# A change to a kernel

A Trainium2 kernel in Tile. Each change is traced through the code before it is run; then its result is given, and at the end why.

## The reference

~~~python
import jax, jax.numpy as jnp
from jax import lax
import numpy as np
D_MODEL = 1024
BATCH = 1
SEQ = 512
DEPTH = 1
CONV_WIDTH = D_MODEL
CONV_K = 3
RET_HEADS = 4
RET_QK_DIM = D_MODEL // RET_HEADS
RET_V_DIM = 2 * RET_QK_DIM
RET_QK = RET_HEADS * RET_QK_DIM
RET_V = RET_HEADS * RET_V_DIM
CHUNK = 128
ROPE_BASE = 10000.0
D_FF = -(-8 * D_MODEL // (3 * 256)) * 256
EPS = 1e-6
IN_SIZES = (CONV_WIDTH, CONV_WIDTH, CONV_WIDTH, RET_QK, RET_QK, RET_V, RET_V, D_MODEL, D_MODEL)
N_IN = sum(IN_SIZES)
kernel_name = "hybrid_shortconv_retention_gated_block"
def rmsnorm(x, g):
    xf = x.astype(jnp.float32)
    y = xf * lax.rsqrt(jnp.mean(xf * xf, axis=-1, keepdims=True) + EPS)
    return (y * g.astype(jnp.float32)).astype(x.dtype)
def rotary(t):
    s, d = t.shape[1], t.shape[-1]
    pos = jnp.arange(s, dtype=jnp.float32)
    freqs = ROPE_BASE ** (-jnp.arange(0, d, 2, dtype=jnp.float32) / d)
    ang = pos[:, None] * freqs[None, :]
    cos = jnp.cos(ang)[None, :, None, :]
    sin = jnp.sin(ang)[None, :, None, :]
    t1, t2 = t[..., : d // 2], t[..., d // 2:]
    return jnp.concatenate([t1 * cos - t2 * sin, t1 * sin + t2 * cos], axis=-1)
def retention_chunkwise(q, k, v, log_gamma, strict):
    b, h, s, dk = q.shape
    dv = v.shape[-1]
    n_chunks = s // CHUNK
    def chunks(t):
        return jnp.moveaxis(t.reshape(b, h, n_chunks, CHUNK, t.shape[-1]), 2, 0)
    idx = jnp.arange(CHUNK, dtype=jnp.float32)
    diff = idx[:, None] - idx[None, :]
    mask = (diff > 0) if strict else (diff >= 0)
    lg = log_gamma[:, None, None]
    intra_decay = jnp.where(mask[None], jnp.exp(jnp.maximum(diff, 0.0)[None] * lg), 0.0)
    xi = jnp.exp((idx + 1.0)[None, :] * log_gamma[:, None])[..., None]
    zeta = jnp.exp((CHUNK - 1.0 - idx)[None, :] * log_gamma[:, None])[..., None]
    chunk_decay = jnp.exp(CHUNK * log_gamma)[:, None, None]
    def step(state, qkv):
        qc, kc, vc = qkv
        scores = jnp.einsum('bhcd,bhmd->bhcm', qc, kc) * intra_decay
        inner = jnp.einsum('bhcm,bhme->bhce', scores, vc)
        cross = jnp.einsum('bhcd,bhde->bhce', qc, state) * xi
        state = chunk_decay * state + jnp.einsum('bhcd,bhce->bhde', kc * zeta, vc)
        return state, inner + cross
    state0 = jnp.zeros((b, h, dk, dv), jnp.float32)
    _, out = lax.scan(step, state0, (chunks(q), chunks(k), chunks(v)))
    return jnp.moveaxis(out, 0, 2).reshape(b, h, s, dv)
def setup_inputs(seed: int = 0) -> dict:
    key = jax.random.key(seed)
    ks = jax.random.split(key, 16)
    f32 = jnp.float32
    def normal(k, shape, scale):
        return jax.random.normal(k, shape, f32) * scale
    def gain(k, shape):
        return 1.0 + 0.05 * jax.random.normal(k, shape, f32)
    base_logit = jnp.log(2.0 ** (5.0 + jnp.arange(RET_HEADS, dtype=f32)) - 1.0)
    return {
        "x": jax.random.normal(ks[0], (BATCH, SEQ, D_MODEL), f32),
        "g_mix": gain(ks[1], (DEPTH, D_MODEL)),
        "w_in": normal(ks[2], (DEPTH, D_MODEL, N_IN), D_MODEL ** -0.5),
        "w_conv": normal(ks[3], (DEPTH, CONV_K, CONV_WIDTH), CONV_K ** -0.5),
        "dec_f": base_logit[None] + 0.01 * jax.random.normal(ks[4], (DEPTH, RET_HEADS), f32),
        "dec_b": base_logit[None] + 0.01 * jax.random.normal(ks[5], (DEPTH, RET_HEADS), f32),
        "g_ret": gain(ks[6], (DEPTH, RET_V)),
        "w_a_out": normal(ks[7], (DEPTH, CONV_WIDTH, D_MODEL), CONV_WIDTH ** -0.5),
        "w_r_out": normal(ks[8], (DEPTH, RET_V, D_MODEL), RET_V ** -0.5),
        "w_o": normal(ks[9], (DEPTH, D_MODEL, D_MODEL), D_MODEL ** -0.5),
        "g_ffn": gain(ks[10], (DEPTH, D_MODEL)),
        "w_ff_gate": normal(ks[11], (DEPTH, D_MODEL, D_FF), D_MODEL ** -0.5),
        "w_ff_up": normal(ks[12], (DEPTH, D_MODEL, D_FF), D_MODEL ** -0.5),
        "w_ff_down": normal(ks[13], (DEPTH, D_FF, D_MODEL), D_FF ** -0.5),
        "g_final": gain(ks[14], (D_MODEL,)),
    }
def reference(x, g_mix, w_in, w_conv, dec_f, dec_b, g_ret, w_a_out, w_r_out, w_o,
              g_ffn, w_ff_gate, w_ff_up, w_ff_down, g_final):
    b, s, _ = x.shape
    dt = x.dtype
    split_points = [int(p) for p in np.cumsum(IN_SIZES)[:-1]]
    for l in range(DEPTH):
        h = rmsnorm(x, g_mix[l])
        proj = h @ w_in[l]
        xc, gb, gc, q, k, v, g_sw, gate_a, gate_r = jnp.split(proj, split_points, axis=-1)
        u = gc * xc
        u_pad = jnp.pad(u, ((0, 0), (CONV_K // 2, CONV_K // 2), (0, 0)))
        conv = u_pad[:, 0:s] * w_conv[l, 0]
        for tap in range(1, CONV_K):
            conv = conv + u_pad[:, tap:tap + s] * w_conv[l, tap]
        y_a = (gb * conv) @ w_a_out[l]
        qf = rotary(q.reshape(b, s, RET_HEADS, RET_QK_DIM).astype(jnp.float32)) * (RET_QK_DIM ** -0.5)
        kf = rotary(k.reshape(b, s, RET_HEADS, RET_QK_DIM).astype(jnp.float32))
        vf = v.reshape(b, s, RET_HEADS, RET_V_DIM).astype(jnp.float32)
        qf, kf, vf = (jnp.transpose(t, (0, 2, 1, 3)) for t in (qf, kf, vf))
        lg_f = jax.nn.log_sigmoid(dec_f[l].astype(jnp.float32))
        lg_b = jax.nn.log_sigmoid(dec_b[l].astype(jnp.float32))
        ret_f = retention_chunkwise(qf, kf, vf, lg_f, strict=False)
        ret_b = jnp.flip(retention_chunkwise(jnp.flip(qf, 2), jnp.flip(kf, 2), jnp.flip(vf, 2),
                                             lg_b, strict=True), 2)
        ret = ret_f + ret_b
        mu = jnp.mean(ret, axis=-1, keepdims=True)
        var = jnp.mean(jnp.square(ret - mu), axis=-1, keepdims=True)
        ret = (ret - mu) * lax.rsqrt(var + EPS)
        ret = jnp.transpose(ret, (0, 2, 1, 3)).reshape(b, s, RET_V) * g_ret[l].astype(jnp.float32)
        y_r = (ret.astype(dt) * jax.nn.silu(g_sw)) @ w_r_out[l]
        merged = jax.nn.sigmoid(gate_a) * y_a + jax.nn.sigmoid(gate_r) * y_r
        x = x + merged @ w_o[l]
        h2 = rmsnorm(x, g_ffn[l])
        x = x + (jax.nn.silu(h2 @ w_ff_gate[l]) * (h2 @ w_ff_up[l])) @ w_ff_down[l]
    return rmsnorm(x, g_final)
_drawn_inputs = setup_inputs
def setup_inputs(seed=0):
    import zlib
    import numpy as np
    out = dict(_drawn_inputs(seed))
    spreads = {}
    factors = {'g_ret': 3.725}
    for name, (base, spread) in spreads.items():
        noise = np.random.default_rng([zlib.crc32(name.encode()), seed]).standard_normal(out[name].shape)
        drawn = base * np.exp(spread * noise) if base else spread * noise
        out[name] = __import__('jax').numpy.asarray(drawn.astype(out[name].dtype))
    for name, factor in factors.items():
        out[name] = (out[name] * factor).astype(out[name].dtype)
    return out
~~~

## The kernel

This version passes the check below. Parts that the changes do not touch are left out, as marked.

~~~python
from contextlib import ExitStack
import numpy as np
import concourse.bacc as bacc
import concourse.bass as bass
import concourse.tile as tile
from concourse import mybir
from concourse._compat import with_exitstack
from concourse.bass_utils import run_bass_kernel_spmd
from concourse.masks import make_identity
F32 = mybir.dt.float32
F32R = mybir.dt.float32r
AF = mybir.ActivationFunctionType
ALU = mybir.AluOpType
P = 128
D = 1024
S = 512
KD = D // P
NB = S // P
HEADS = 4
QK = 256
VD = 512
FF = 2816
NFB = FF // P
EPS = 1e-6
C_XC, C_GB, C_GC, C_Q, C_K, C_V, C_G, C_GA, C_GR = (
    0, 1024, 2048, 3072, 4096, 5120, 7168, 9216, 10240)
O_GMIX, O_GFFN, O_GRET, O_CONV, N_COLS = 0, 8, 16, 32, 56
CH = 2048
QH = CH // 2
NQ = NFB // 2
FF_PARTS = ((0, 3), (3, 4), (7, 4))
WARM = 8
AHEAD = 2
LEAD = 4
EARLY = 3
WIDTH = {"w": 512, "x": 256, "a": 512, "f": 256, "d": 512}
FORMS = ("b11", "t1", "t2", "b21", "t3", "t4", "b22")
NEEDS = {"b11": "b11", "b21": "b21", "t1": "b12", "t2": "b22"}
FIRST_PRODUCTS = ((0, "b11"), (0, "b21"), (1, "b11"), (1, "b21"), (2, "b11"))
def beside(q):
    if q == 0:
        return (2, "b21"), (3, "b11")
    if q < 5:
        return None, ((q + 6) // 2, "b21" if q % 2 else "b11")
    return (q, "b21"), (q + 1, "b11") if q + 1 < NQ else None
def plan():
    out = []
    def a(name, col):
        out.append(("c", name, 0, 8, col, 256))
    def b(name, row, nk, col, nc):
        out.append(("c", name, row, nk, col, nc))
    def quad(c0, c1):
        for name in FORMS:
            for u in (0, 2):
                out.append(("q", ("w", c0, c1), name, u, 2))
    for h in range(EARLY):
        for r in (0, 512):
            b("w_in", r, 4, (C_Q + h * QK, C_K + h * QK), 512)
    for h in range(HEADS):
        quad(C_V + h * VD, C_G + h * VD)
        if h >= EARLY:
            a("w_in", C_Q + h * QK)
            a("w_in", C_K + h * QK)
    for c in (0, 512):
        quad(C_GA + c, C_GR + c)
    for c0, c1 in ((C_XC, C_GC), (C_XC + 256, C_GC + 256), (C_GB, C_GB + 256)):
        for name in FORMS:
            out.append(("q", ("x", c0, c1), name, 0, 4))
    for s in (2, 3):
        for c in (C_XC, C_GC, C_GB):
            a("w_in", c + s * 256)
    for h in range(HEADS):
        for c in (0, 512):
            b("w_r_out", h * VD, 4, c, 512)
    for name in FORMS:
        for u in (0, 2):
            out.append(("q", ("a",), name, u, 2))
    for r in (0, 512):
        for c in (0, 512):
            b("w_o", r, 4, c, 512)
    def f(q, *names):
        for n in names:
            out.append(("q", ("f", q), n, 0, 4))
    for q, name in FIRST_PRODUCTS:
        f(q, name)
    for q0, n in FF_PARTS:
        for q in range(q0, q0 + n):
            between, behind = beside(q)
            f(q, "t1", "t2")
            if between:
                f(*between)
            f(q, "t3")
            if behind:
                f(*behind)
            f(q, "t4", "b22")
        units = [(name, u) for name in FORMS for u in range(0, n, 2)]
        if q0 + n == NQ:
            i = units.index(("b21", 2))
            units[i:i + 3] = units[i + 1:i + 3] + units[i:i + 1]
        for name, u in units:
            out.append(("q", ("d", q0), name, u, min(2, n - u)))
    return out
PLAN = plan()
BLOCKS = [x for x in PLAN if x[0] == "c"]
SUMMED = (("f", 0), ("f", 1))
def loads():
    out = []
    for i, x in enumerate(PLAN):
        if x[0] == "q":
            _, quad, name, u, nk = x
            need = name if quad in SUMMED else NEEDS.get(name)
            if need:
                out.append((i, quad, need, u, nk * WIDTH[quad[0]]))
    return out + [(len(PLAN), quad, "b12", 0, 4 * WIDTH[quad[0]]) for quad in SUMMED]
LOADS = loads()
QUARTERS = [x for x in LOADS if x[2][0] == "b"]
@with_exitstack
def block_kernel(ctx: ExitStack, tc: tile.TileContext, xT, xtok, wpack, wquad, cols, decs, rot, g_ffn, g_final, out):
    nc = tc.nc
    const = ctx.enter_context(tc.tile_pool(name="const", bufs=1))
    big = ctx.enter_context(tc.tile_pool(name="big", bufs=14))
    wpool = ctx.enter_context(tc.tile_pool(name="wpool", bufs=5))
    tmp = ctx.enter_context(tc.tile_pool(name="tmp", bufs=9))
    small = ctx.enter_context(tc.tile_pool(name="small", bufs=4))
    psum = ctx.enter_context(tc.tile_pool(name="psum", bufs=8, space=bass.MemoryType.PSUM))
    misc = ctx.enter_context(tc.tile_pool(name="misc", bufs=2))
    rawp = ctx.enter_context(tc.tile_pool(name="raw", bufs=10))
    dram = ctx.enter_context(tc.tile_pool(name="dram", bufs=1, space=bass.MemoryType.DRAM))
    def misctile(n, name):
        return misc.tile([P, D + 8], F32, tag="misc", name=name)[:, 0:n]
    def bigtile(dt=F32, n=4):
        return big.tile([P, n, 512], dt, tag="big", name="big", padded_shape=[P, 4, 512])
    def t512(dt=F32):
        return tmp.tile([P, 512], dt, tag="t512", name="t512")
    def bank():
        return psum.tile([P, 512], F32, tag="bank", name="bank")
    def split(src, hi, lo, scale=None, round=None):
        if scale is None:
            first = (round or nc.scalar.copy)(hi, src)
            nc.vector.tensor_tensor(out=lo, in0=src, in1=hi.bitcast(F32), op=ALU.subtract)
        else:
            first = nc.scalar.activation(hi, src, AF.Copy, scale=scale)
            nc.vector.scalar_tensor_tensor(
                out=lo, in0=src, scalar=scale, in1=hi.bitcast(F32),
                op0=ALU.mult, op1=ALU.subtract)
        return first
    def transpose(out, src):
        for b in range(4):
            for q in range(4):
                i = src[32 * b:32 * b + 32].rearrange("p j (i q c) -> p j i q c", q=4, c=32)
                o = out[32 * q:32 * q + 32].rearrange("p i (j b c) -> p j i b c", b=4, c=32)
                nc.vector.transpose(o[:, :, :, b, :], i[:, :, :, q, :])
# ... lines 153 to 156 left out
    def unit(inbig=False):
        if inbig:
            t = bigtile(F32R)
            return t[:, 0:2, :].rearrange("p a b -> p (a b)"), t[:, 2:4, :].rearrange("p a b -> p (a b)")
        hi = wpool.tile([P, QH], F32R, tag="whi", name="whi")
        lo = wpool.tile([P, QH], F32R, tag="wlo", name="wlo")
        return hi, lo
    def prefetch_block(pieces, loads, splits, inbig):
        i = block[0]
        block[0] += 1
        st = [rawtile(), rawtile()]
        units = []
        per = max(1, pieces // 2)
        m = QH // per
        for c, (o, n) in enumerate(((0, 512), (512, 512), (QH, QH)) if pieces > 2 else ((0, QH), (QH, QH))):
            if loads:
                loads(c)
            nc.sync.dma_start(st[o // QH][:, o % QH:o % QH + n], wpack[i][:, o:o + n])
        for half in range(2):
            hi, lo = unit(inbig)
            units.append((hi, lo))
            for c in range(per):
                sl = slice(c * m, (c + 1) * m)
                round = None if made else nc.vector.tensor_copy
                made.append(split(st[half][:, sl], hi[:, sl], lo[:, sl], round=round))
                if splits:
                    splits(half * per + c)
        return units
    raws = {}
    wsum = {(quad, f): dram.tile([P, QH], F32, name=f"{f}{quad[0]}{quad[1]}")
            for quad in SUMMED for f in ("t1", "t2", "t3", "t4")}
    def quarter(quad, name, u=0):
        return wquad[next(i for i, x in enumerate(QUARTERS) if x[1:4] == (quad, name, u))]
    steps = [(quad, f, g, add) for group in (
        (("t1", "b11", 0), ("t3", "b22", 0)), (("t1", "b12", 1), ("t3", "b12", 1)),
        (("t2", "t1", 0),), (("t2", "b22", 1),), (("t4", "t2", 0),), (("t4", "b21", 1),))
        for quad in SUMMED for f, g, add in group]
    def sum_step(behind=None):
        if steps:
            quad, f, g, add = steps.pop(0)
            src = wsum[quad, g] if g[0] == "t" else quarter(quad, g)
            with tc.issue_after(behind.ins):
                if add:
                    nc.gpsimd.dma_start(out=wsum[quad, f], in_=src, accum_op=ALU.add, max_dma_last_dim=4 * CH)
                else:
                    nc.gpsimd.dma_start(wsum[quad, f], src)
    def rawtile():
        return rawp.tile([P, QH], F32, tag="raw", name="raw")
    loaded = [0]
    def load_raws(upto):
        while loaded[0] < len(LOADS) and LOADS[loaded[0]][0] <= upto:
            _, quad, name, u, n = LOADS[loaded[0]]
            t = rawtile()
            src = wsum[quad, name] if name[0] == "t" else quarter(quad, name, u)
            nc.sync.dma_start(t[:, 0:n], src[:, 0:n])
            raws[quad, name, u] = t
            loaded[0] += 1
    def prefetch_form(quad, f, u, nk):
        n = nk * WIDTH[quad[0]]
        if quad in SUMMED:
            here, more = f, None
        else:
            here = {"t1": "b11", "t2": "b11", "t4": "b11", "t3": "b12"}.get(f, f)
            more = {"t1": "b12", "t2": "b22", "t4": "b21", "t3": "b22"}.get(f)
        t = raws[quad, here, u][:, 0:n]
        if more:
            nc.vector.tensor_tensor(out=t, in0=t, in1=raws[quad, more, u][:, 0:n], op=ALU.add)
        hi, lo = unit()
        split(t, hi[:, 0:n], lo[:, 0:n])
        return [(hi, lo)]
    def prefetch(pieces=1, loads=None, splits=None):
# ... lines 228 to 233 left out
        if x[0] == "c":
            units = prefetch_block(pieces, loads, splits, x[1] == "w_o" and x[2] == 512 and x[4] == 512)
        else:
            units = prefetch_form(*x[1:])
        ready.append((x, units))
        return True
    def take():
        if not ready:
            prefetch()
        x, units = ready.pop(0)
        while sum(len(u) for _, u in ready) < AHEAD and prefetch():
            pass
        return x, units
    class Chunk:
        def __init__(self):
            x, self.units = take()
            _, _, _, self.nk, _, self.nc = x
        def w(self, k, c0, n):
            per = self.nk // 2
            hi, lo = self.units[k // per]
            o = (k % per) * self.nc + c0
            return hi[:, o:o + n], lo[:, o:o + n]
    def mm3(ps, left, right, first, last):
        (lh, ll), (rh, rl) = left, right
        nc.tensor.matmul(ps, lh, rh, start=first, stop=False)
        nc.tensor.matmul(ps, lh, rl, start=False, stop=False)
        nc.tensor.matmul(ps, ll, rh, start=False, stop=last)
    def act_pair(tiles, k, sl=slice(0, S)):
        hi, lo = tiles
        return hi[k // 4][:, k % 4, sl], lo[k // 4][:, k % 4, sl]
    def feature_major(rhs, evict, block0=0):
        c = Chunk()
        for m in range(2):
            ps = bank()
            for k in range(8):
                mm3(ps, c.w(k, m * P, P), act_pair(rhs, k), k == 0, k == 7)
            evict(block0 + m, ps)
    def token_major(lhs, row0, chunks, evict, before=None):
# ... lines 272 to 283 left out
    def prod(w, x, ps, start, stop=True):
        (wh, wl), (xh, xl) = w, x
        for s in range(2):
            o = ps[:, s * 256:(s + 1) * 256]
            for k in range(4):
                c = slice(k * 256 + s * P, k * 256 + (s + 1) * P)
                for i, (l, r) in enumerate(((wh, xh), (wh, xl), (wl, xh))):
                    nc.tensor.matmul(o, l[:, c], r[:, k], start=start and s == 0 and k == 0 and i == 0,
                                     stop=stop and k == 3 and i == 2, skip_group_check=True)
    def fm_quad(forms, ev11, ev21, ev22, ev12):
        def w():
            return take()[1][0]
        a, d, b = bank(), bank(), bank()
        prod(w(), forms["a11"], a, True)
        p1 = snap(a)
        prod(w(), forms["s1"], d, True)
        prod(w(), forms["s2"], a, False)
        u2 = snap(a)
        prod(w(), forms["a12"], b, True)
        nc.vector.tensor_tensor(out=p1, in0=b, in1=p1, op=ALU.add)
        ev11(p1)
        prod(w(), forms["s3"], a, False)
        u3 = snap(a)
        nc.vector.tensor_tensor(out=u3, in0=d, in1=u3, op=ALU.subtract)
        ev22(u3)
        prod(w(), forms["a22"], a, False)
        ev21(a)
        prod(w(), forms["s4"], d, False)
        nc.vector.tensor_tensor(out=u2, in0=d, in1=u2, op=ALU.subtract)
        ev12(u2)
    def prod_tm(n, lhs, pss, start, stop=False, evict=None, part=None):
        w = []
        for u in part or range(0, n, 2):
# ... lines 317 to 319 left out
            else:
                w.append((u, x))
                if u + 2 < n:
                    continue
                units = w
            for tt in range(2):
                for u0, (wh, wl) in units:
                    for k in range(u0, min(u0 + 2, n)):
                        c = slice((k - u0) * 512, (k - u0 + 1) * 512)
                        xh, xl = lhs(k, slice(tt * P, (tt + 1) * P))
                        for i, (l, r) in enumerate(((xh, wh), (xh, wl), (xl, wh))):
                            nc.tensor.matmul(pss[tt], l, r[:, c], start=start and k == 0 and i == 0,
                                             stop=stop and k == n - 1 and i == 2, skip_group_check=True)
                if evict:
                    evict(tt)
    def snap(ps):
        t = t512()
        nc.scalar.copy(t, ps)
        return t
    def strassen(n, forms, ev11, ev21, ev22, ev12):
        a, d, b = ([bank(), bank()] for _ in range(3))
        prod_tm(n, forms["a11"], a, True)
        p1 = [snap(x) for x in a]
        prod_tm(n, forms["s1"], d, True)
        prod_tm(n, forms["s2"], a, False)
        u2 = [snap(x) for x in a]
        prod_tm(n, forms["a12"], b, True, True)
        for tt in range(2):
            nc.vector.tensor_tensor(out=p1[tt], in0=b[tt], in1=p1[tt], op=ALU.add)
            ev11(tt, p1[tt])
        prod_tm(n, forms["s3"], a, False)
        u3 = [snap(x) for x in a]
        for tt in range(2):
            nc.vector.tensor_tensor(out=u3[tt], in0=d[tt], in1=u3[tt], op=ALU.subtract)
            ev22(tt, u3[tt])
        prod_tm(n, forms["a22"], a, False, True)
        for tt in range(2):
            ev21(tt, a[tt])
        prod_tm(n, forms["s4"], d, False, True)
        for tt in range(2):
            nc.vector.tensor_tensor(out=u2[tt], in0=d[tt], in1=u2[tt], op=ALU.subtract)
            ev12(tt, u2[tt])
    def of(pair, o=0):
        return lambda k, sl: tuple(t[:, k, sl.start + o:sl.stop + o] for t in pair)
    cols_sb = const.tile([P, N_COLS], F32, name="cols_sb")
    nc.scalar.dma_start(cols_sb, cols)
    ones = const.tile([P, P], F32, name="ones")
    nc.vector.memset(ones, 1.0)
    ones_r = const.tile([P, P], F32R, name="ones_r")
    nc.scalar.copy(ones_r, ones)
    warm = bank()
    for _ in range(WARM):
# ... lines 372 to 376 left out
    def quarters():
        return ([bigtile(F32R), bigtile(F32R)], [bigtile(F32R), bigtile(F32R)])
    xu = quarters()
    xs = [bigtile(), bigtile()]
    def load_x(k, n=1):
        nc.sync.dma_start(xs[k // 4][:, k % 4:k % 4 + n, :], xT[:, k:k + n, :])
    def split_x(k):
        split(xs[k // 4][:, k % 4, :], xu[0][k // 4][:, k % 4, :], xu[1][k // 4][:, k % 4, :],
              gmix[:, k:k + 1])
    def split_two(k):
        split_x(k)
        split_x(k + 1)
    def split_next(k):
        with tc.issue_after(made[0].ins):
            split_x(k)
    prefetch(4, lambda c: load_x(c, 1 + c // 2), split_next)
    prefetch(2, lambda c: load_x(4 + 2 * c, 2), lambda c: split_two(4 + 2 * c))
    rcs = misctile(D, "rcs").rearrange("p (i n) -> p i n", i=2)
    nc.sync.dma_start(rcs, rot)
    ident = const.tile([P, P], F32, name="ident")
    make_identity(nc, ident)
    mhalf = const.tile([P, 8], F32, name="mhalf")
    nc.gpsimd.memset(mhalf, -0.5)
    class SumSq:
        def __init__(self):
            self.acc = None
        def add(self, src):
            sq = t512()
            nc.scalar.activation(sq, src, AF.Square)
            if self.acc is None:
                self.acc = t512()
                nc.vector.tensor_copy(self.acc, sq)
            else:
                nc.vector.tensor_tensor(out=self.acc, in0=self.acc, in1=sq, op=ALU.add)
        def split(self):
            self.hi, self.lo = t512(F32R), t512(F32R)
            split(self.acc, self.hi, self.lo)
        def rstd_tokens(self):
# ... lines 415 to 419 left out
            r = small.tile([P, NB], F32, tag="rtok", name="rtok", bufs=2)
            v = small.tile([P, NB], F32, tag="rtokv", name="rtokv", bufs=2)
            nc.vector.tensor_scalar(
                out=v, in0=ps[:, 0:2 * NB].rearrange("p (n two) -> p n two", two=2)[:, :, 0],
                scalar1=1.0 / D, scalar2=EPS, op0=ALU.mult, op1=ALU.add)
            nc.gpsimd.tensor_tensor(out=r, in0=v, in1=mhalf[:, 0:NB], op=ALU.pow)
            diag = t512()
# ... lines 427 to 430 left out
        def rstd_row(self):
            ps = bank()
            nc.tensor.matmul(ps, ones_r, self.diag[0], start=True, stop=False)
            nc.tensor.matmul(ps, ones_r, self.diag[1], start=False, stop=True)
            return ps
# ... lines 436 to 440 left out
    def decays():
        d = []
        for base, op in ((0, ALU.max), (-384, ALU.min)):
            delta = t512(mybir.dt.int32)
            nc.gpsimd.iota(delta, pattern=[[1, 512]], base=base, channel_multiplier=-1)
            d.append(t512())
            nc.vector.tensor_scalar(out=d[-1], in0=delta, scalar1=0.0, scalar2=None, op0=op)
        for h in range(HEADS):
            f, g = t512(), t512()
            nc.scalar.activation(f, d[0], AF.Exp, scale=lgam[:, h:h + 1])
            nc.scalar.activation(g, d[1], AF.Exp, scale=lgam[:, 4 + h:5 + h])
            nc.vector.tensor_tensor(out=f[:, 0:P], in0=f[:, 0:P], in1=g[:, 384:512], op=ALU.mult)
            store(tabs[h][:, 0:384], g[:, 0:384])
            store(tabs[h][:, 384:896], f)
    def kept(name):
        return dram.tile([P, 4, 512], F32, name=name)
    tabs = [dram.tile([P, 896], F32, name=f"tab{h}") for h in range(HEADS)]
# ... lines 458 to 462 left out
    zd = [[dram.tile([P, n, 4, 256], F32, name=f"z{i}{n}{j}") for i in range(2)]
          for j, n in enumerate((2, 2, 2, 1))]
    def keep(dst, src):
        hi, lo = t512(F32R), t512(F32R)
        split(src, hi, lo)
        for d, t in zip(dst, (hi, lo)):
            store(d, t.bitcast(F32))
    def store(dst, t):
        return nc.gpsimd.dma_start(dst, t)
    rrow = None
    early = []
    for h in range(EARLY):
        pss = [bank() for _ in range(4)]
        for kk in range(8):
# ... lines 477 to 480 left out
            if (h, kk) == (1, 1):
                rrow = snap(ss.rstd_row())
                xg = quarters()
                for k in range(8):
                    xk = xs[k // 4][:, k % 4, :]
                    nc.vector.scalar_tensor_tensor(out=xk, in0=xk, scalar=gmix[:, k:k + 1], in1=rrow,
                                                   op0=ALU.mult, op1=ALU.mult)
                for i in range(2):
                    for k in (0, 2):
                        split(xs[i][:, k:k + 2, :], xg[0][i][:, k:k + 2, :], xg[1][i][:, k:k + 2, :])
            for m in range(4):
                mm3(pss[m], c.w(kk % 4, m * P, P), act_pair(xu, kk), kk == 0, kk == 7)
        t = bigtile()
        for m in range(4):
            nc.scalar.copy(t[:, m, :], pss[m])
        early.append(t)
    def form_tile():
        t = big.tile([P, 2, 4, 256], F32R, tag="big", name="xform", padded_shape=[P, 2, 4, 256])
        return t[:, 0], t[:, 1]
    def sums(a11, a12, a21, a22):
        out = {}
        for name, o, in0, in1, op in (
                ("s1", a22, a21, a22, ALU.subtract), ("s3", a21, a11, a21, ALU.subtract),
                ("s2", a11, a22, a11, ALU.subtract), ("s4", a12, a12, a11, ALU.add)):
            nc.vector.tensor_tensor(out=o, in0=in0, in1=in1, op=op)
            out[name] = form_tile()
            split(o, *out[name])
        return out
    xf = sums(*(xs[i][:, :, o:o + 256] for o in (0, 256) for i in range(2)))
    for n, i, o in (("a11", 0, 0), ("a12", 1, 0), ("a22", 1, 256)):
        xf[n] = tuple(t[i][:, :, o:o + 256] for t in xg)
    xforms = {n: of(t) for n, t in xf.items()}
    dec = const.tile([P, 8], F32, name="dec")
    nc.sync.dma_start(dec, decs)
    lw = const.tile([P, 6, 8], F32, name="lw")
# ... lines 516 to 520 left out
    nc.vector.reciprocal(lw[:, 3], lw[:, 3])
    nc.vector.tensor_tensor(out=lw[:, 2], in0=lw[:, 2], in1=lw[:, 3], op=ALU.mult)
    nc.vector.tensor_tensor(out=lw[:, 3], in0=lw[:, 2], in1=lw[:, 2], op=ALU.mult)
    nc.vector.tensor_scalar(out=lw[:, 4], in0=lw[:, 3], scalar1=1.0 / 19, scalar2=1.0 / 17,
                            op0=ALU.mult, op1=ALU.add)
    for j in range(15, 0, -2):
        nc.vector.tensor_tensor(out=lw[:, 4], in0=lw[:, 4], in1=lw[:, 3], op=ALU.mult)
        nc.vector.tensor_scalar_add(lw[:, 4], lw[:, 4], 1.0 / j)
    nc.vector.scalar_tensor_tensor(out=lw[:, 4], in0=lw[:, 2], scalar=2.0, in1=lw[:, 4],
                                   op0=ALU.mult, op1=ALU.mult)
    lgam = const.tile([P, 8], F32, name="lgam")
    nc.vector.tensor_scalar_min(lgam, dec, 0.0)
    nc.vector.tensor_tensor(out=lgam, in0=lgam, in1=lw[:, 4], op=ALU.subtract)
    nc.vector.tensor_scalar_mul(lgam[:, 4:8], lgam[:, 4:8], -1.0)
    def rotate(h, j, t1, t2, table):
        cos, sin = table[:, 0, :], table[:, 1, :]
        for i, (c1, c2, op) in enumerate(((cos, sin, ALU.subtract), (sin, cos, ALU.add))):
            a, b = t512(), t512()
            nc.vector.tensor_tensor(out=a, in0=t1, in1=c1, op=ALU.mult)
            nc.vector.tensor_tensor(out=b, in0=t2, in1=c2, op=ALU.mult)
            nc.vector.tensor_tensor(out=a, in0=a, in1=b, op=op)
            keep([t[:, 2 * j + i, :] for t in qkd[h]], a)
    rcn = misctile(D, "rcn").rearrange("p (i n) -> p i n", i=2)
    for i in range(2):
        nc.vector.tensor_tensor(out=rcn[:, i, :], in0=rcs[:, i, :], in1=rrow, op=ALU.mult)
    held = [(h, j) for h in range(EARLY) for j in range(2)]
    def turn_one():
        if held:
            h, j = held.pop(0)
            rotate(h, j, early[h][:, 2 * j, :], early[h][:, 2 * j + 1, :], rcn)
    def do_qk(h):
        for j in range(2):
            pss = []
            feature_major(xg, lambda m, ps: pss.append(ps))
            rotate(h, j, *pss, rcs)
    def do_quad(left, right, func, func_left=None):
        def ev_sum(dst, o, f):
            def ev(tt, t):
                if f:
                    nc.scalar.activation(t, t, f)
                last = store(dst[:, o + tt, :], t)
                if tt and not o:
                    sum_step(last)
            return ev
        def ev21(tt, ps):
            t = t512()
            nc.scalar.activation(t, ps, func_left or AF.Copy)
            last = store(left[:, 2 + tt, :], t)
            if tt:
                turn_one()
                sum_step(last)
        strassen(4, xforms, ev_sum(left, 0, func_left), ev21, ev_sum(right, 2, func), ev_sum(right, 0, func))
    decays()
    for h in range(HEADS):
        do_quad(vd[h], sgd[h], AF.Silu)
        if h >= EARLY:
            do_qk(h)
    for j in range(2):
        do_quad(gad[j], grd[j], AF.Sigmoid, AF.Sigmoid)
    while held:
        turn_one()
    def conv(m, b, u, c):
        nc.scalar.activation(c, u[:, 0:512], AF.Copy, scale=wconv[:, 3 * b:3 * b + 1])
        for tap in (1, 2):
            nc.vector.scalar_tensor_tensor(
                out=c, in0=u[:, tap:tap + 512], scalar=wconv[:, 3 * b + tap:3 * b + tap + 1],
                in1=c, op0=ALU.mult, op1=ALU.add)
    def u_tile():
        u = misctile(2 * 514, "u").rearrange("p (m n) -> p m n", m=2)
        nc.vector.memset(u[:, :, 0:1], 0.0)
        nc.vector.memset(u[:, :, 513:514], 0.0)
        return u
    def z_forms(s, z):
        x1, x2 = z[:, :, 0:256], z[:, :, 256:512]
        def put(j, t):
            n = t.shape[1]
            hl = [t512(F32R)[:, 0:256 * n].rearrange("p (f t) -> p f t", f=n) for _ in range(2)]
            split(t, *hl)
            for d, x in zip(zd[j], hl):
                store(d[:, :, s, :], x.bitcast(F32))
        v, w = (t512().rearrange("p (f t) -> p f t", f=2) for _ in range(2))
        put(0, x1)
        for o, a, b, op in ((v[:, 0], x2[:, 0], x2[:, 1], ALU.subtract), (v[:, 1], x1[:, 0], x2[:, 0], ALU.subtract),
                            (w[:, 0], v[:, 0], x1[:, 0], ALU.subtract), (w[:, 1], x1[:, 1], w[:, 0], ALU.add)):
            nc.vector.tensor_tensor(out=o, in0=a, in1=b, op=op)
        put(1, v)
        put(2, w)
        put(3, x2[:, 1:2])
    def do_mix(s):
        us, c = [], bigtile()[:, 0:2, :]
        feature_major(xg, lambda m, ps: us.append(snap(ps)))
        u = u_tile()
        def ev_c(m, ps):
            nc.vector.tensor_tensor(out=u[:, m, 1:513], in0=ps, in1=us[m], op=ALU.mult)
            conv(m, 2 * s + m, u[:, m], c[:, m])
        feature_major(xg, ev_c)
        def ev_b(m, ps):
            nc.vector.tensor_tensor(out=c[:, m], in0=ps, in1=c[:, m], op=ALU.mult)
        feature_major(xg, ev_b)
        z_forms(s, c)
    T1, T2 = slice(0, 256), slice(256, 512)
    def halves(t):
        return t.rearrange("p (m t) -> p m t", m=2)
    def mix_quads():
        c = bigtile().rearrange("p (s m) t -> p s m t", s=2)
        for s in range(2):
            u, got = u_tile(), {}
            def ev21(ps):
                nc.vector.tensor_tensor(out=u[:, :, 257:513], in0=halves(ps), in1=halves(got["c2"]), op=ALU.mult)
            def ev12(t):
                nc.vector.tensor_tensor(out=u[:, :, 1:257], in0=halves(got["x1"]), in1=halves(t), op=ALU.mult)
            fm_quad(xf, lambda t: got.update(x1=t), ev21, lambda t: got.update(c2=t), ev12)
            for m in range(2):
                conv(m, 2 * s + m, u[:, m], c[:, s, m])
        def times(s, t):
            def ev(b):
                o = c[:, s, :, t]
                nc.vector.tensor_tensor(out=o, in0=halves(b), in1=o, op=ALU.mult)
            return ev
        fm_quad(xf, times(0, T1), times(0, T2), times(1, T2), times(1, T1))
        for s in range(2):
            z_forms(s, c[:, s])
    def load(src, dt=F32):
        t = bigtile(dt)
        nc.sync.dma_start(t if dt == F32 else t.bitcast(F32), src)
        return t
    def load_head(h):
        tab = misctile(896, "tab")
        nc.sync.dma_start(tab, tabs[h])
        return [load(t, F32R) for t in qkd[h]], tab, load(vd[h]), load(sgd[h])
    def do_scores(qk, tab):
        p = (bigtile(F32R), bigtile(F32R))
        for mb in range(NB):
            ps = bank()
            for d in range(2):
                sl = slice(mb * P, (mb + 1) * P)
                mm3(ps, (qk[0][:, 2 + d, sl], qk[1][:, 2 + d, sl]), (qk[0][:, d, :], qk[1][:, d, :]),
                    d == 0, d == 1)
            t = t512()
            o = (3 - mb) * P
            nc.vector.scalar_tensor_tensor(out=t, in0=ps, scalar=QK ** -0.5, in1=tab[:, o:o + 512],
                                           op0=ALU.mult, op1=ALU.mult)
            split(t, p[0][:, mb, :], p[1][:, mb, :])
        return p
    def split_v(v):
        vv = (bigtile(F32R), bigtile(F32R))
        for k in (0, 2):
            split(v[:, k:k + 2, :], vv[0][:, k:k + 2, :], vv[1][:, k:k + 2, :])
        return vv
    def do_pv(p, vv, sg):
        for nb in range(NB):
            ps = bank()
            sl = slice(nb * P, (nb + 1) * P)
# ... lines 674 to 676 left out
            st = small.tile([P, 6], F32, tag="bnst", name="bnst")
            mv = small.tile([P, 4], F32, tag="bnmv", name="bnmv")
# ... lines 679 to 683 left out
            nc.vector.scalar_tensor_tensor(out=t, in0=ps, scalar=mv[:, 0:1], in1=t,
                                           op0=ALU.subtract, op1=ALU.mult)
            nc.scalar.activation(t, t, AF.Copy, scale=mv[:, 3:4])
    def do_t(h, t):
        tt = bigtile()
        transpose(tt, t)
        yr = (bigtile(F32R), bigtile(F32R))
        for eb in range(4):
            split(tt[:, eb, :], yr[0][:, eb, :], yr[1][:, eb, :], gret[:, 4 * h + eb:4 * h + eb + 1])
        return [yr[0]], [yr[1]]
    def load_z(groups):
        for j in groups:
            names = (("a11", "a12"), ("s1", "s3"), ("s2", "s4"), ("a22",))[j]
            t = [big.tile([P, 2, 4, 256], F32R, tag="big", name="zform") for _ in names]
            parts = t if len(names) == 2 else [t[0][:, 0:1], t[0][:, 1:2]]
            for x, d in zip(parts, zd[j]):
                nc.gpsimd.dma_start(x.bitcast(F32), d)
            for i, name in enumerate(names):
                zf[name] = of([x[:, i] for x in parts])
    ysum, zf = [], {}
    def do_wr(h, yr):
        if h == 0:
            ysum.extend([bigtile(), bigtile()])
        for half in range(2):
            def ev(nb, ps):
                t = ysum[half][:, nb, :]
                if h == 0:
                    nc.scalar.copy(t, ps)
                else:
                    nc.vector.tensor_tensor(out=t, in0=ps, in1=t, op=ALU.add)
                if h == HEADS - 1:
                    nc.vector.tensor_tensor(out=t, in0=t, in1=sgr[half][:, nb, :], op=ALU.mult)
            token_major(yr, 0, 1, ev)
    mix_quads()
    nxt = load_head(0)
    p = do_scores(nxt[0], nxt[1])
    vv, sg = split_v(nxt[2]), nxt[3]
    do_mix(2)
    yr = None
    for h in range(HEADS):
# ... lines 724 to 735 left out
        if h == 0:
            do_mix(3)
        else:
            if h == HEADS - 1:
# ... lines 740 to 742 left out
    load_z((3,))
    sga = [bigtile(), bigtile()]
    for t, d in zip(sga, gad):
        nc.gpsimd.dma_start(t, d)
    do_wr(HEADS - 1, yr)
    mt = ([], [])
    def merge(half, o):
        def ev(tt, ya):
            t = sga[half][:, o + tt, :]
            nc.vector.tensor_tensor(out=t, in0=ya, in1=t, op=ALU.mult)
            nc.vector.tensor_tensor(out=t, in0=t, in1=ysum[half][:, o + tt, :], op=ALU.add)
        return ev
    def turn(half):
        hi, lo = bigtile(F32R), bigtile(F32R)
        mt[0].append(hi)
        mt[1].append(lo)
        for nb in range(NB):
            ps = bank()
            for k in range(4):
                nc.tensor.transpose(ps[:, k * P:(k + 1) * P], sga[half][:, nb, k * P:(k + 1) * P], ident)
            ps = ps.rearrange("p (k t) -> p k t", k=4)
            sl = slice(nb * P, (nb + 1) * P)
            split(ps, hi[:, :, sl], lo[:, :, sl])
    strassen(4, zf, merge(0, 0), merge(0, 2), merge(1, 2), merge(1, 0))
    turn(0)
    y = [bigtile(), bigtile()]
    for half in range(2):
        nc.sync.dma_start(y[half], xtok[:, :, half * 512:(half + 1) * 512])
    ydr = dram.tile([S, D], F32, name="ydr")
# ... lines 772 to 774 left out
    def ev_o(nb, pss):
        ac = small.tile([P, 6], F32, tag="fin", name="ac")
# ... lines 777 to 782 left out
        nc.vector.tensor_scalar(out=ac[:, 3:4], in0=ac[:, 0:1], scalar1=1.0 / D, scalar2=EPS,
                                op0=ALU.mult, op1=ALU.add)
        nc.vector.scalar_tensor_tensor(out=ac[:, 4:5], in0=ac[:, 1:2], scalar=1.0 / D,
                                       in1=ac[:, 3:4], op0=ALU.mult, op1=ALU.add)
        nc.gpsimd.tensor_tensor(out=ac[:, 5:6], in0=ac[:, 4:5], in1=mhalf[:, 0:1], op=ALU.pow)
        hs = []
        for half in range(2):
            h = t512()
            nc.vector.scalar_tensor_tensor(out=h, in0=y[half][:, nb, :], scalar=ac[:, 5:6],
                                           in1=gb[:, half * 512:(half + 1) * 512], op0=ALU.mult, op1=ALU.mult)
            hs.append(h)
        return hs
    def tr_o(nb, hs):
        th, o = nb // 2, (nb % 2) * P
        if nb % 2 == 0:
            t = bigtile()
            for q in range(2):
                XF[q, th] = form_tile()
# ... lines 801 to 811 left out
    for half in range(2):
# ... lines 813 to 816 left out
        if half == 0:
            turn(1)
            po.append([bank() for _ in range(NB)])
    cs = [Chunk(), Chunk()]
    hs = [None] * NB
    for nb in range(NB):
        for half in range(2):
            for k in range(4):
                mm3(po[half][nb], act_pair(mt, 4 + k, slice(nb * P, (nb + 1) * P)), cs[half].w(k, 0, 512),
                    False, k == 3)
        if nb:
# ... lines 828 to 834 left out
    def act_tiles(names):
        hi, lo = bigtile(F32R), bigtile(F32R)
        for j, n in enumerate(names):
            act[n] = tuple(t[:, 2 * j:2 * j + 2, :].rearrange("p a (b c) -> p (a b) c", c=256) for t in (hi, lo))
        return hi.rearrange("p (f a) (b c) -> p f (a b) c", f=2, c=256), \
            lo.rearrange("p (f a) (b c) -> p f (a b) c", f=2, c=256)
    def gated(q, th, g, u):
        q0, _ = part_of[q]
        i = q - q0
        if not gates.get(q0):
            t = bigtile(F32R)
            gates[q0] = [act_tiles(("a11", "a12")), act_tiles(("s1", "s3")), act_tiles(("s2", "s4"))]
            act["a22"] = tuple(t[:, 2 * j:2 * j + 2, :].rearrange("p a (b c) -> p (a b) c", c=256)
                               for j in range(2))
        s = t512()
        nc.scalar.activation(s, g, AF.Silu)
        nc.vector.tensor_tensor(out=s, in0=u, in1=s, op=ALU.mult)
        def both(j, t):
            split(t.rearrange("p (s t) -> p s t", s=2), *(x[:, :, i, :] for x in gates[q0][j]))
        E, O = slice(0, 256), slice(256, 512)
# ... lines 855 to 858 left out
        gates[q, th] = s
        if (q, 1 - th) not in gates:
            return
        x1, x2 = gates.pop((q, 0)), gates.pop((q, 1))
        v, w = t512(), t512()
        for o, a, b, op in ((v[:, E], x2[:, E], x2[:, O], ALU.subtract), (v[:, O], x1[:, E], x2[:, E], ALU.subtract),
                            (w[:, E], v[:, E], x1[:, E], ALU.subtract), (w[:, O], x1[:, O], w[:, E], ALU.add)):
            nc.vector.tensor_tensor(out=o, in0=a, in1=b, op=op)
        both(1, v)
        both(2, w)
    heads_of = {}
    def first_tokens(q, name):
        _, (w,) = take()
        ps = bank()
        if name == "b11":
            prod(w, XF[0, 0], ps, True)
            heads_of[q] = {"a": ps, "p1": snap(ps)}
        else:
            prod(w, XF[1, 0], ps, True)
            g = heads_of[q]["p1"]
            nc.vector.tensor_tensor(out=g, in0=ps, in1=g, op=ALU.add)
# ... lines 880 to 883 left out
        _, (w,) = take()
# ... lines 885 to 895 left out
        _, (w,) = take()
# ... lines 897 to 901 left out
        _, (w,) = take()
        prod(w, XF[1, 1], a, False)
        gated(q, 1, a, u3)
        _, (w,) = take()
# ... lines 906 to 908 left out
    def add_y(t, nb, half):
        nc.gpsimd.dma_start(out=ydr[nb * P:(nb + 1) * P, half * 512:(half + 1) * 512], in_=t, accum_op=ALU.add)
    def act_forms():
        return {name: of(t) for name, t in act.items()}
    def down(n):
        strassen(n, act_forms(), lambda tt, t: add_y(t, tt, 0), lambda tt, ps: add_y(snap(ps), 2 + tt, 0),
                 lambda tt, t: add_y(t, 2 + tt, 1), lambda tt, t: add_y(t, tt, 1))
    def form(name, o, in0, in1, op):
        nc.vector.tensor_tensor(out=o, in0=in0, in1=in1, op=op)
        XF[name] = form_tile()
        split(o, *XF[name])
# ... lines 920 to 936 left out
    def rows(nb, half):
        return ydr[nb * P:(nb + 1) * P, half * 512:(half + 1) * 512]
# ... lines 939 to 942 left out
    acs = [small.tile([P, 8], F32, tag="fin", name="fin") for _ in range(NB)]
    done = [0] * NB
    def snap_y(ps, nb, half, sign):
        yt = y[half][:, nb, :]
        nc.scalar.activation(yt, ps, AF.Copy, scale=sign)
        nc.gpsimd.dma_start(out=yt, in_=rows(nb, half), accum_op=ALU.add)
    def to_y(ps, nb, half):
        yt, ac, i = y[half][:, nb, :], acs[nb], done[nb]
        add = nc.vector.tensor_tensor(out=yt, in0=ps, in1=yt, op=ALU.add)
        sq = t512()
        square = nc.scalar.activation(sq, yt, AF.Square, accum_out=ac[:, i:i + 1])
        if i == 0:
            nc.gpsimd.tensor_scalar(out=ac[:, 4:5], in0=ac[:, 0:1], scalar1=1.0 / D, scalar2=EPS,
                                    op0=ALU.mult, op1=ALU.add)
        done[nb] += 1
        return add, square
    def rms(nb):
        ac = acs[nb]
        nc.vector.scalar_tensor_tensor(out=ac[:, 5:6], in0=ac[:, 1:2], scalar=1.0 / D,
                                       in1=ac[:, 4:5], op0=ALU.mult, op1=ALU.add)
        nc.gpsimd.tensor_tensor(out=ac[:, 7:8], in0=ac[:, 5:6], in1=mhalf[:, 0:1], op=ALU.pow)
    def gain(nb, half):
        yt = y[half][:, nb, :]
        nc.vector.tensor_tensor(out=yt, in0=yt, in1=gf[:, half * 512:(half + 1) * 512], op=ALU.mult)
    def put(nb):
        for half in (1, 0):
            yt = y[half][:, nb, :]
            if half == 0 and nb < 2:
                nc.scalar.activation(yt, yt, AF.Copy, scale=acs[nb][:, 7:8])
            else:
                nc.vector.scalar_tensor_tensor(out=yt, in0=yt, scalar=acs[nb][:, 7:8],
                                               in1=gf[:, half * 512:(half + 1) * 512],
                                               op0=ALU.mult, op1=ALU.mult)
            nc.sync.dma_start(out[nb * P:(nb + 1) * P, half * 512:(half + 1) * 512], yt)
# ... lines 977 to 979 left out
    for tt in range(2):
# ... lines 981 to 983 left out
    for tt in range(2):
# ... lines 985 to 987 left out
    for tt in range(2):
# ... lines 989 to 991 left out
    for tt in range(2):
        to_y(d[tt], 2 + tt, 1)
    for tt in range(2):
        to_y(b[tt], tt, 0)
    held = []
    def ev(ps, nb, half):
        add, square = to_y(ps, nb, half)
        if held:
            with tc.issue_after(add.ins), tc.issue_after(square.ins):
                put(held.pop())
        else:
            gain(0, 0)
            gain(1, 0)
        rms(nb)
        held.append(nb)
# ... lines 1007 to 1009 left out
def pack_weights(arrays):
    out = np.empty((len(BLOCKS), P, CH), np.float32)
    for i, (_, name, row, nk, col, ncol) in enumerate(BLOCKS):
        cols = [col] if isinstance(col, int) else col
        blk = np.concatenate([arrays[name][row:row + nk * P, c:c + ncol // len(cols)] for c in cols], axis=1)
        out[i] = blk.reshape(nk, P, ncol).transpose(1, 0, 2).reshape(P, CH)
    return out
def pack_quads(w_in, w_a, gate, up, down):
    out = np.zeros((len(QUARTERS), P, QH), np.float32)
    for i, (_, (kind, *q), name, u, n) in enumerate(QUARTERS):
# ... lines 1020 to 1030 left out
def rotation():
    pos = np.arange(S, dtype=np.float32)
    e = -np.arange(0, QK, 2, dtype=np.float32) / np.float32(QK)
    freqs = np.power(np.float64(10000.0), e.astype(np.float64)).astype(np.float32)
    ang = (freqs[:, None] * pos[None, :]).astype(np.float64)
    return np.stack([np.cos(ang), np.sin(ang)], axis=1).astype(np.float32)
def by_partition(v, n):
    return v.reshape(n, P).T
def kernel(**inputs):
# ... lines 1040 to 1058 left out
    args = [nc.dram_tensor(n, v.shape, F32, kind="ExternalInput").ap() for n, v in arrays.items()]
    args.append(nc.dram_tensor("y", (S, D), F32, kind="ExternalOutput").ap())
# ... lines 1061 to 1065 left out
~~~

## The check

Each version is built for the chip and then run in the instruction-level simulator with its race detector on. The run must end, and the outputs must be finite and agree with the reference within bounds. A version can fail by a data race, a semaphore race, a deadlock, NaN or inf, wrong values, a read of memory that it has not written, or a refusal by the build. The simulator fills memory that was never written with NaN and refuses most reads of bytes that still belong to an earlier tile. Tile gives a tile its slot at its first write; tiles of one tag take their slots in the order in which the code first writes them, while other ready work may be reordered; a deadlock over slots is found when the kernel is built. The race detector takes semaphore waits and drains, with what follows from them, as order. Queue order serves between TensorE's matmuls and transposes, except in the row-tile case below; on another engine it does not order a compute instruction's write after an earlier compute instruction's read, whatever the distance. It also counts as data races, when nothing orders them, two engines on one PSUM bank and 32-partition quadrant, reads included; two matmuls from different row tiles of one tiling mode into one bank and quadrant; and two Pool instructions in which different Q7 cores both read or both write the same 16 partitions, the cores being counted from each operand's start partition. A wait on an engine's compute instruction covers its earlier compute instructions. Most reads of SBUF or PSUM bytes last written under another tensor's name are refused, padding included.

## Change 1, to the kernel above

~~~diff
--- before.py
+++ after.py
@@ -63,12 +63,12 @@
             a("w_in", C_K + h * QK)
     for c in (0, 512):
         quad(C_GA + c, C_GR + c)
-    for c0, c1 in ((C_XC, C_GC), (C_XC + 256, C_GC + 256), (C_GB, C_GB + 256)):
+    for c0, c1 in ((C_XC, C_GC), (C_XC + 256, C_GC + 256), (C_GB, C_GB + 256),
+                   (C_XC + 512, C_GC + 512), (C_XC + 768, C_GC + 768)):
         for name in FORMS:
             out.append(("q", ("x", c0, c1), name, 0, 4))
     for s in (2, 3):
-        for c in (C_XC, C_GC, C_GB):
-            a("w_in", c + s * 256)
+        a("w_in", C_GB + s * 256)
     for h in range(HEADS):
         for c in (0, 512):
             b("w_r_out", h * VD, 4, c, 512)
@@ -102,7 +102,8 @@
     return out
 PLAN = plan()
 BLOCKS = [x for x in PLAN if x[0] == "c"]
-SUMMED = (("f", 0), ("f", 1))
+XC = tuple(("x", C_XC + o, C_GC + o) for o in (512, 768))
+SUMMED = (*XC, ("f", 0), ("f", 1))
 def loads():
     out = []
     for i, x in enumerate(PLAN):
@@ -187,10 +188,12 @@
             for quad in SUMMED for f in ("t1", "t2", "t3", "t4")}
     def quarter(quad, name, u=0):
         return wquad[next(i for i, x in enumerate(QUARTERS) if x[1:4] == (quad, name, u))]
-    steps = [(quad, f, g, add) for group in (
-        (("t1", "b11", 0), ("t3", "b22", 0)), (("t1", "b12", 1), ("t3", "b12", 1)),
-        (("t2", "t1", 0),), (("t2", "b22", 1),), (("t4", "t2", 0),), (("t4", "b21", 1),))
-        for quad in SUMMED for f, g, add in group]
+    def sums_of(quads):
+        return [(quad, f, g, add) for group in (
+            (("t1", "b11", 0), ("t3", "b22", 0)), (("t1", "b12", 1), ("t3", "b12", 1)),
+            (("t2", "t1", 0),), (("t2", "b22", 1),), (("t4", "t2", 0),), (("t4", "b21", 1),))
+            for quad in quads for f, g, add in group]
+    steps = sums_of(SUMMED[:2]) + sums_of(SUMMED[2:])
     def sum_step(behind=None):
         if steps:
             quad, f, g, add = steps.pop(0)
@@ -559,7 +562,7 @@
                 if f:
                     nc.scalar.activation(t, t, f)
                 last = store(dst[:, o + tt, :], t)
-                if tt and not o:
+                if tt:
                     sum_step(last)
             return ev
         def ev21(tt, ps):
@@ -597,7 +600,8 @@
             hl = [t512(F32R)[:, 0:256 * n].rearrange("p (f t) -> p f t", f=n) for _ in range(2)]
             split(t, *hl)
             for d, x in zip(zd[j], hl):
-                store(d[:, :, s, :], x.bitcast(F32))
+                last = store(d[:, :, s, :], x.bitcast(F32))
+            sum_step(last)
         v, w = (t512().rearrange("p (f t) -> p f t", f=2) for _ in range(2))
         put(0, x1)
         for o, a, b, op in ((v[:, 0], x2[:, 0], x2[:, 1], ALU.subtract), (v[:, 1], x1[:, 0], x2[:, 0], ALU.subtract),
@@ -606,32 +610,25 @@
         put(1, v)
         put(2, w)
         put(3, x2[:, 1:2])
-    def do_mix(s):
-        us, c = [], bigtile()[:, 0:2, :]
-        feature_major(xg, lambda m, ps: us.append(snap(ps)))
-        u = u_tile()
-        def ev_c(m, ps):
-            nc.vector.tensor_tensor(out=u[:, m, 1:513], in0=ps, in1=us[m], op=ALU.mult)
-            conv(m, 2 * s + m, u[:, m], c[:, m])
-        feature_major(xg, ev_c)
-        def ev_b(m, ps):
-            nc.vector.tensor_tensor(out=c[:, m], in0=ps, in1=c[:, m], op=ALU.mult)
-        feature_major(xg, ev_b)
-        z_forms(s, c)
     T1, T2 = slice(0, 256), slice(256, 512)
     def halves(t):
         return t.rearrange("p (m t) -> p m t", m=2)
+    def xc_quad(s, c):
+        u, got = u_tile(), {}
+        def ev21(ps):
+            nc.vector.tensor_tensor(out=u[:, :, 257:513], in0=halves(ps), in1=halves(got["c2"]), op=ALU.mult)
+        def ev12(t):
+            nc.vector.tensor_tensor(out=u[:, :, 1:257], in0=halves(got["x1"]), in1=halves(t), op=ALU.mult)
+        fm_quad(xf, lambda t: got.update(x1=t), ev21, lambda t: got.update(c2=t), ev12)
+        for m in range(2):
+            conv(m, 2 * s + m, u[:, m], c[:, m])
+    cs = []
     def mix_quads():
-        c = bigtile().rearrange("p (s m) t -> p s m t", s=2)
+        for _ in range(2):
+            cs.append(bigtile().rearrange("p (s m) t -> p s m t", s=2))
+        c = cs[0]
         for s in range(2):
-            u, got = u_tile(), {}
-            def ev21(ps):
-                nc.vector.tensor_tensor(out=u[:, :, 257:513], in0=halves(ps), in1=halves(got["c2"]), op=ALU.mult)
-            def ev12(t):
-                nc.vector.tensor_tensor(out=u[:, :, 1:257], in0=halves(got["x1"]), in1=halves(t), op=ALU.mult)
-            fm_quad(xf, lambda t: got.update(x1=t), ev21, lambda t: got.update(c2=t), ev12)
-            for m in range(2):
-                conv(m, 2 * s + m, u[:, m], c[:, s, m])
+            xc_quad(s, c[:, s])
         def times(s, t):
             def ev(b):
                 o = c[:, s, :, t]
@@ -640,6 +637,14 @@
         fm_quad(xf, times(0, T1), times(0, T2), times(1, T2), times(1, T1))
         for s in range(2):
             z_forms(s, c[:, s])
+        for s in (2, 3):
+            xc_quad(s, cs[1][:, s - 2])
+    def do_mix(s):
+        c = cs[1][:, s - 2]
+        def ev_b(m, ps):
+            nc.vector.tensor_tensor(out=c[:, m], in0=ps, in1=c[:, m], op=ALU.mult)
+        feature_major(xg, ev_b)
+        z_forms(s, c)
     def load(src, dt=F32):
         t = bigtile(dt)
         nc.sync.dma_start(t if dt == F32 else t.bitcast(F32), src)
~~~

### Trace

1. Hunks in order.
- `plan()`: two more "x" quads, `(512, 2560)` and `(768, 2816)`; for s in 2, 3 only the `C_GB` block stays.
- `XC`, `SUMMED`: four summed quads; touches `LOADS`, `QUARTERS`, `wsum`, `prefetch_form`.
- `sums_of`, `steps`: 16 XC steps, then 16 "f" steps, Pool DMAs into DRAM.
- `ev_sum`: `sum_step` now also fires for o = 2.
- `put` in `z_forms`: one `sum_step` per `put`.
- Old `do_mix` removed; `xc_quad` added (tags misc, t512, bank); `cs` holds two big tiles.
- `mix_quads` ends with `xc_quad` 2 and 3; new `do_mix` multiplies `cs[1]` by the gb product.

2. Names of `wsum`: the name is `f"{f}{quad[0]}{quad[1]}"`. This gives t1x512, t1x768, t1f0, t1f1 and so on, 16 distinct names, so no two share a tag in the `bufs=1` DRAM pool. Each is [128, 1024] = 4 × `WIDTH["x"]` = 4 × 256, which matches n in `prefetch_form`.

3. Are the XC sums traced before their loads? A group list holds 2+2+1+1+1+1 = 8 steps per quad, 16 per pair of quads. Each `do_quad` fires at tt = 1 in ev11, ev22, ev21 and ev12, which is 4 steps (3 before; 6 × 3 = 18 ≥ 16 fits the passing code). Six `do_quad` calls give 24 steps. Steps 1-16 (XC) end in the fourth call, h = 3. The XC entries of `PLAN` come after three other "x" quads, and `take` looks ahead `AHEAD` = 2 units, with `LEAD` = 4. The call of `load_raws` lies in the left-out lines of `prefetch`. With those constants the t1 load is traced during the third "x" quad, long after step 16.

4. The "f" sums: steps 17-24 come from the two gate quads. `z_forms(0)` and `z_forms(1)` make four `put` calls each, steps 25-32. The list is then empty, and `if steps:` makes the calls from `do_mix(2)` and `do_mix(3)` do nothing. The first "f" entry follows `w_o` in `PLAN`, so all 32 are traced in time. `last` is the second `store`, a Pool DMA like the earlier uses, and it has `.ins`.

5. Order among the sum DMAs of one quad: t1 = b11, t3 = b22, t1 += b12, t3 += b12, t2 = t1, t2 += b22, t4 = t2, t4 += b21. The Trainium skill, DMA: Bandwidth & Descriptors, states that two DMAs on one queue are not ordered and that accumulation must issue from GpSimd. Both are met: `nc.gpsimd.dma_start`, and `wsum` entries are pool tiles, so Tile places waits on each read after write. The values equal the unsummed path, where `t` is updated in place: b11+b12, then +b22, then +b21, and b12+b22.

6. Sources: `quarter(quad, "b12")` needs an entry in `QUARTERS`. `loads()` appends `(len(PLAN), quad, "b12", 0, ...)` for every quad in `SUMMED`; b11, b21 and b22 enter through `need = name`. How `pack_quads` fills an "x" quarter and how `kernel` sizes `wquad` are left out; `out` is shaped from `len(QUARTERS)`.

7. Raw tiles for a summed quad: seven loads for its seven forms, each used by one `split`, tag raw with 10 slots. `here, more = f, None` reads `raws[quad, f, 0]`, written by `load_raws` at the same plan index. No raw tile of a summed quad is read by more than one form.

8. Does consumption match `PLAN`? Order of `take`: `xc_quad` 0, 1, the `times` quad (GB), `xc_quad` 2, 3, seven forms each; then `do_mix(2)` takes one `Chunk` (GB+512) and `do_mix(3)` one (GB+768). `do_mix(3)` runs at h = 0 and `do_wr` in the `else` branch, as before, so `w_r_out` follows. The sequences agree.

9. Indices: s = 2 uses xc columns 512-767 and gc 2560-2815; `conv` gets b = 4, 5, and s = 3 gives 6, 7, with `wconv` columns up to 23. `cs[1][:, s - 2]` is [128, 2, 512], `c[:, m]` is [128, 512], written by the `AF.Copy` in `conv` before the taps read it. `u` has columns 0 and 513 set, 1:257 from ev12 and 257:513 from ev21, so 0:514 is all written. In `do_mix`, `feature_major` passes m = 0, 1, with one PSUM input and one SBUF input on VectorE, which is legal. The later `cs = [Chunk(), Chunk()]` rebinds the same local only after `do_mix(3)` has been traced.

10. misc tag, 2 slots: `rcs` and `rcn` finish in `rotate`. Then u0, u1, u2, u3, `tab`. u2 takes the slot of u0 after conv 0, and `tab` of head 0 waits for u2 to finish, which depends on nothing later. The old `u_tile` calls between `tab` loads are gone, so pressure falls in the head loop.

11. big tag, 14 slots, during `mix_quads`: `xg` 4, forms s1, s3, s2, s4 4, `cs[0]`, `cs[1]`: 10. `xs`, `xu` and `early` are finished. `cs[1]` is created early but takes its slot at conv 4.

12. After `mix_quads`: the four forms are released at the end of `xc_quad(3)`, and `cs[0]` after `z_forms(1)`. `xg[*]` 4 and `cs[1]` stay: 5. `load_head(0)` adds qk hi, qk lo, v, sg: 9. `do_scores` adds p: 11. `split_v` adds vv: 13, with qk released after the scores (11) and v after the split (10). These loads may wait for the forms, whose readers need only weights already traced before them.

13. Is there a slot cycle in the h = 0 trip? Before the change `do_mix(2)` held one tile c until `z_forms(2)`, and `do_mix(3)` took another at its conv. Now `cs[1]` is held through the gap. Lines 724-735 are left out. Live at entry: `xg` 4, `cs[1]`, p 2, vv 2, sg = 10. The printed helpers callable there add `load_head(1)` 4, reaching 14; `do_pv` allocates no printed big tile and frees p and vv (10); scores 2 (12, then 10 after qk), `split_v` 2 (12, then 11), `do_t` 3 (14, with sg freed after the transpose). In the old code c was taken at `do_mix(3)` with this same set live, so the count there is equal. A peak earlier in the trip gains one tile. The printed lines give a maximum of 14 and no cycle; the exact order is unseen.

14. t512 and PSUM: `fm_quad` holds p1, u2, u3 and banks a, d, b. `got["x1"]` and `got["c2"]` are among them. `z_forms` holds v, w and two `hl` tiles, whose `store` now shares the Pool queue with sum DMAs. For their data those wait only on earlier sum DMAs, so they delay but do not block. Nine slots cover 3 + 4.

15. Removed waits: old `do_mix` ordered snap, `u`, conv, `ev_b`. The remaining link, conv to `ev_b` on `cs[1]`, is a tile dependence that Tile tracks.

16. No fault follows from the printed lines. The riskiest new access is the load of `wsum[XC, "t1".."t4"]` in `load_raws`, closed by `if tt: sum_step(last)`, which traces all 16 steps by the fourth `do_quad`. The residual risk is a slot deadlock on the big tag from step 13. The forecast is a pass.

Verdict before the run: it passes the check (chance of passing: 66 in 100).

### Result

The version passed the check.

## Why change 1 passed

A near version produced NaN or inf:

~~~text
NonfiniteError: t2f0_90 has 131072 nan elements, 100%
~~~

From that version to this one:

~~~diff
--- before.py
+++ after.py
@@ -601,5 +601,6 @@
             split(t, *hl)
             for d, x in zip(zd[j], hl):
-                store(d[:, :, s, :], x.bitcast(F32))
+                last = store(d[:, :, s, :], x.bitcast(F32))
+            sum_step(last)
         v, w = (t512().rearrange("p (f t) -> p f t", f=2) for _ in range(2))
         put(0, x1)
~~~

The tightest place is the count of `sum_step` calls against the length of `steps`. The rule comes from the code: each call pops one DMA, and a `wsum` tile is written only by the steps that get popped. The original kernel had 16 steps and 6 × 3 = 18 calls from `do_quad`. Adding `XC` to `SUMMED` raises the list to 32 steps, while `if tt:` raises the `do_quad` calls only to 6 × 4 = 24.

`sum_step(last)` in `put` closes the gap. `z_forms(0)` and `z_forms(1)` call `put` four times each and pop steps 25 to 32, before any "f" entry of `PLAN` is loaded.

The near version lacks that call, so the printed calls stop at 24. Steps 17 to 24 complete t1 and t3 of `("f", 0)` and `("f", 1)`. Step 25 is `("t2", "t1", 0)` for `("f", 0)`, so `t2f0` is never written. `f(q, "t1", "t2")` makes it the first unwritten sum to be loaded. The simulator fills unwritten memory with NaN, and 128 × 1024 = 131072 matches the message's "131072 nan elements, 100%". The message does not name the reader; it is likely the `dma_start` in `load_raws`. Neither version was run on a chip.

The trace in hindsight. One detail of step 10 is off: u0 is read by `conv` for b = 0 and b = 1, so u2 gets its slot only after both, which changes nothing in the conclusion. Step 4 decided it: 24 steps from `do_quad` plus 8 from `put` cover all 32. Step 16 ranked the `XC` loads as riskiest, but their 16 steps were already covered by the old 18 calls; the near run shows that the exposed access was `t2f0`. Step 3 rested on the left-out use of `LEAD` and `load_raws` in `prefetch`, step 6 on left-out `pack_quads`, and steps 8 and 13 on a guessed order of the head loop. The pass settles these for the build and the simulator: no slot deadlock on tag big, and the new quarters are packed correctly.

To carry over. When a change lengthens a work list that is drained one item per call from scattered hooks, such as `steps` and `sum_step`, count the calls traced before the first load of each item's result. Then identify the item that the last call reaches.
